# A change to a kernel

A Trainium2 kernel in Tile. Each change is traced through the code before it is run; then its result is given, and at the end why.

## The inputs

From the reference program:

~~~python
D_MODEL = 1024
BATCH = 1
SEQ = 256
DEPTH = 2
N_BRANCH = 4
HEAD_DIM = 64
BRANCH_WIDTH = D_MODEL // N_BRANCH
N_HEADS = BRANCH_WIDTH // HEAD_DIM
NORM_EPS = 1e-6
RW_DECAY_LORA = 64
RW_AAA_LORA = 64
RW_GATE_LORA = 128
RW_DECAY_SCALE = 0.606531
RW_LN_EPS = 64e-5
SB_BLOCK = 128
RET_CHUNK = 128
RET_GN_EPS = 1e-5
ROPE_BASE = 10000.0
CONV_WIDTH = 31
CONV_LN_EPS = 1e-5
D_FF = 2816
N_EXPERTS = 8
TOP_K = 2
D_FF_EXPERT = 1408
MOE_BLOCK = 256
RW_IN = 3 * BRANCH_WIDTH + RW_DECAY_LORA + RW_AAA_LORA + RW_GATE_LORA
SB_IN = 3 * BRANCH_WIDTH
RET_IN = 4 * BRANCH_WIDTH
CONV_IN = 2 * BRANCH_WIDTH
N_IN = RW_IN + SB_IN + RET_IN + CONV_IN
MIX_SPLITS = [RW_IN, RW_IN + SB_IN, RW_IN + SB_IN + RET_IN]
RW_SPLITS = [BRANCH_WIDTH, 2 * BRANCH_WIDTH, 3 * BRANCH_WIDTH,
             3 * BRANCH_WIDTH + RW_DECAY_LORA, 3 * BRANCH_WIDTH + RW_DECAY_LORA + RW_AAA_LORA]
DEPTH_2 = 1
N_HEADS_2 = 8
N_KV_GROUPS = 2
GROUP_SIZE = N_HEADS_2 // N_KV_GROUPS
CMP_STRIDE = 16
def setup_inputs(seed=0):
    out = dict(first_inputs(seed))
    for name, value in second_inputs(seed + 1).items():
        if name != "x":
            out[name + "_2"] = value
    return out
def setup_inputs(seed=0):
    import zlib
    import numpy as np
    out = dict(_drawn_inputs(seed))
    spreads = {}
    factors = {'rw_w2': 3.013,
     'rw_k_k': 15.136,
     'rw_ln_b': 8.0,
     'sb_q_norm': 3.072,
     'sb_k_norm': 2.737,
     'conv_b': 7.087,
     'conv_ln_b': 8.0,
     'q_norm_gain_2': 8.0,
     'k_norm_gain_2': 8.0,
     'cmp_b1_2': 8.0,
     'lru_ba_2': 64.0,
     'lru_bx_2': 45.236,
     'rel_bias_2': 5.845}
    for name, (base, spread) in spreads.items():
        noise = np.random.default_rng([zlib.crc32(name.encode()), seed]).standard_normal(out[name].shape)
        drawn = base * np.exp(spread * noise) if base else spread * noise
        out[name] = __import__('jax').numpy.asarray(drawn.astype(out[name].dtype))
    for name, factor in factors.items():
        out[name] = (out[name] * factor).astype(out[name].dtype)
    return out
~~~

## The kernel

This version passes the check below. Parts that the changes do not touch are left out, as marked.

~~~python
import math
from contextlib import ExitStack
import numpy as np
import concourse.bass as bass
import concourse.tile as tile
from concourse import mybir
F32 = mybir.dt.float32
F32R = mybir.dt.float32r
I32 = mybir.dt.int32
AF = mybir.ActivationFunctionType
OP = mybir.AluOpType
AX = mybir.AxisListType
PSUM = bass.MemoryType.PSUM
DRAM = bass.MemoryType.DRAM
P = 128
T = 256
# ... lines 17 to 22 stand in the diff
_C = {}
def _constants():
    s = np.arange(P)[:, None]
    t = np.arange(P)[None, :]
    f = np.float32
    same = (s // 64) == (t // 64)
    lt = (s < t).astype(f)
    d = np.arange(P) % 64
    tt = np.arange(T)
    mix = {}
    mix["reset"] = np.broadcast_to((tt % 64 != 0).astype(f), (P, T))
    mix["mq"] = (same & (s <= t)).astype(f)
    mix["mk"] = (same & (s < t)).astype(f)
    mix["l1t"] = ((s // 2 == t // 2) & (t % 2 == 1) & (s % 2 == 0)).astype(f)
    for m in (2, 4, 8, 16, 32):
        mix[f"lv{m}"] = ((s // (2 * m) == t // (2 * m)) & ((s // m) % 2 == 1) & ((t // m) % 2 == 0)).astype(f)
    mix["id64"] = (np.arange(P)[:, None] % 64 == np.arange(64)[None, :]).astype(f)
    mix["ntri"] = np.where(s >= t, -1.0, 0.0).astype(f)
    mix["lt"] = lt
    mix["neg"] = np.where(s < t, 0.0, NEG).astype(f)
    perm = np.zeros((P, P), f)
    perm[np.arange(P), (np.arange(P) // 64) * 64 + (d + 32) % 64] = 1.0
    mix["perm"] = perm
    inv = (10000.0 ** (-np.arange(0, 64, 2, dtype=np.float64) / 64)).astype(f)
    ang = (tt[None, :].astype(f) * inv[d % 32][:, None]).astype(np.float64)
    mix["cos"] = np.cos(ang).astype(f)
    mix["sin"] = (np.sin(ang) * np.where(d < 32, -1.0, 1.0)[:, None]).astype(f)
    mix["le"] = (s <= t).astype(f)
    lg = np.log(1.0 - 2.0 ** (-5.0 - np.arange(4)))
    pos = np.arange(2)[None, :, None] * P + np.arange(P)[:, None, None]
    mix["gs"] = (np.exp(-pos * lg) * 0.125).reshape(P, 8)
    mix["gt"] = np.exp(pos * lg).reshape(P, 8)
# ... lines 55 to 68 stand in the diff
            o += v.shape[1]
        res[g] = np.ascontiguousarray(np.concatenate([np.asarray(v, f) for v in blocks.values()], axis=1))
    dist = 255 - np.arange(384)
    n = np.maximum(dist, 0)
    nf = np.maximum(n, 1).astype(f)
    large = 16 + (np.log(nf / f(16)) / f(math.log(128 / 16)) * f(16)).astype(np.int32)
    large = np.minimum(large, 31)
    bucket = np.where(n < 16, n, large)
    line = np.zeros((33, 384), f)
# ... lines 78 to 85 left out
def build(tc, I, out, dbg=None, upto=99):
    nc = tc.nc
    V, S, G = nc.vector, nc.scalar, nc.gpsimd
    dma = nc.sync.dma_start
    es = ExitStack()
    nosync = mybir.DependencyInfo(mybir.DependencyClass.NoSync, mybir.DependencyReason.DATA)
    def dump(name, ap):
        if dbg is not None and name in dbg:
            nc.gpsimd.dma_start(out=dbg[name], in_=ap)
    cp = es.enter_context(tc.tile_pool(name="cp", bufs=1))
    wp = es.enter_context(tc.tile_pool(name="wp", bufs=4))
    pp = es.enter_context(tc.tile_pool(name="pp", bufs=4, space=PSUM))
    dp = es.enter_context(tc.tile_pool(name="dp", bufs=1, space=DRAM))
    rec = [None]
    class Recorded:
        def __getattr__(self, name):
            def call(*a, **k):
                i = getattr(nc.tensor, name)(*a, **k)
                if rec[0] is not None:
                    rec[0].append(i)
                return i
            return call
    TE = Recorded()
    def behind_fill(chain, fill, places):
        for c, f in places:
# ... lines 111 to 116 stand in the diff
        if chain:
            k = id(b)
            if k in last_in and last_in[k][0] is b:
                tc.add_manual_dep(i.ins, last_in[k][1].ins.name, nosync, reason="bank order")
            last_in[k] = (b, i)
        return i
    ap_ = es.enter_context(tc.tile_pool(name="acts", bufs=1))
    ctile = {}
    late = {}
    def cload(g, pool, eng):
        ctile[g] = pool.tile(list(_CONST[g].shape), F32, name=g)
        eng.dma_start(out=ctile[g], in_=I[g])
    def C(k):
        g, o, n = _C[k]
        return ctile[g][:, o:o + n]
# ... lines 132 to 137 left out
    def loaded_rows(pool, items, name, eng, hold=lambda i: i):
        n = sum(r for _, _, r in items)
        rows = pool.tile([P, P], F32, name=name + "r", tag=name + "r", bufs=1)
        if n < P:
            hold(V.memset(rows, 0.0))
        o, where = 0, {}
        for key, src, r in items:
            where[key] = (o, r)
            if src.shape[-1] == 64:
                for hf in range(2):
                    eng.dma_start(out=rows[o:o + r, hf * 64:hf * 64 + 64], in_=src)
            else:
                eng.dma_start(out=rows[o:o + r, :], in_=src)
            o += r
        return rows, n, where, name
    def turned_columns(loaded, hold=lambda i: i):
        rows, n, where, name = loaded
# ... lines 155 to 157 left out
        hold(V.tensor_copy(out=cols[:, 0], in_=ps[:, :n]))
# ... lines 159 to 165 left out
        S.copy(out=hi, in_=src)
        V.tensor_sub(out=lo, in0=src, in1=hi)
    def wsplit(raw, k, n, perm=False):
        with tc.high_priority(offset=HP[0]):
            return wsplit_(raw, k, n, perm)
    HP = [0, 0]
    more = {"pool": None, "raw": 0, "split": 0, "few": 0, "lead": 0}
    turn = {"raw": 0, "split": 0}
    lead = {"n": 0, "ops": (), "hold": (), "late": None}
    behind = []
    def slot(kind, shapes):
# ... lines 177 to 180 left out
        at = min(more["lead"], own)
        if t_ < at or t_ >= at + 3:
            t_ -= 3 * (t_ >= at)
            return [more["pool"].tile(sh, dt, name=nm, tag=f"{nm}x{t_}", bufs=1) for nm, sh, dt in shapes]
        return [wp.tile(sh, dt, name=nm, tag=nm, bufs=3) for nm, sh, dt in shapes]
    def spare(pool, raw, split_, lead=0):
        more.update(pool=pool, raw=raw, split=split_, few=0, lead=lead)
        turn.update(raw=0, split=0)
    def wsplit_(raw, k, n, perm):
# ... lines 190 to 200 left out
        else:
            a = S.copy(out=h, in_=raw)
            i = V.tensor_sub(out=o, in0=raw, in1=h)
            if lead["n"]:
                lead["n"] -= 1
                if lead["late"] and not lead["n"]:
                    tc.add_manual_dep(i.ins, lead["late"].ins.name, nosync, reason="choice first")
                for x, y in zip((a, i), lead["ops"]):
                    tc.add_manual_dep(x.ins, y.ins.name, nosync, reason="activations first")
                for r in lead["hold"]:
                    tc.add_manual_dep(r.ins, i.ins.name, nosync, reason="first half first")
                lead["hold"] = ()
            if behind:
                tc.add_manual_dep(i.ins, behind.pop().ins.name, nosync, reason="norm first")
        return h, o
    def wload(src, k, n, rows=False, pinned=False):
        with tc.high_priority(offset=HP[1]):
            return wload_(src, k, n, rows, pinned)
    def wload_(src, k, n, rows, pinned):
# ... lines 220 to 227 left out
        elif rows:
# ... lines 229 to 235 left out
    def wstream(W, c0, cn, K, perm=False, rows=False, raw=None, pre=None):
        if raw is not None:
# ... lines 238 to 241 left out
        for k0 in range(0, K, per):
            kn = min(per, K - k0)
            rs = slice(k0 * P, (k0 + kn) * P)
            src = [W[rs, a:a + w] for a, w in c0] if isinstance(c0, list) else W[rs, c0:c0 + cn]
            raw = pre.pop(0) if pre else wload(src, kn, cn, rows)
# ... lines 247 to 249 left out
                h, o = wsplit(raw[:, k1:k1 + ks], ks, cn, perm)
                yield k0 + k1, ks, h, o
    def dense(W, c0, cn, K, act, jobs, perm=False, rows=False, raw=None, pre=None):
        kth = lambda a, kc: a[kc // 2][:, kc % 2] if isinstance(a, list) else a[:, kc]
        res, regions = [], []
        cur, used = None, 512
# ... lines 256 to 262 stand in the diff
                used += T
            else:
# ... lines 265 to 271 stand in the diff
                    used += n
                res.append((cur, aps))
        first = {}
        for k0, ks, h, o in wstream(W, c0, cn, K, perm, rows, raw, pre):
            for kk in range(ks):
                kc = k0 + kk
                ah, al = kth(act[0], kc), kth(act[1], kc)
                for b, isfirst, kind, off, n, ap, j in regions:
                    if kind == "T":
                        ps = ((h[:, kk, off:off + n], ah), (h[:, kk, off:off + n], al), (o[:, kk, off:off + n], ah))
                    else:
                        x0, x1 = ah[:, j * P:(j + 1) * P], al[:, j * P:(j + 1) * P]
                        ps = ((x0, h[:, kk, off:off + n]), (x0, o[:, kk, off:off + n]), (x1, h[:, kk, off:off + n]))
                    for q, (a, m) in enumerate(ps):
                        st = kc == 0 and q == 0
                        i = TE.matmul(ap, a, m, start=st and isfirst, stop=kc == K - 1 and q == 2, skip_group_check=True)
                        if st:
                            if isfirst:
                                first[id(b)] = i
                            else:
                                tc.add_manual_dep(i.ins, first[id(b)].ins.name, nosync, reason="bank order")
        return [r[1] for r in res], [r[0] for r in res]
    def inv_sqrt(pool, sums, n, mul, add, nm):
        st = pool.tile([P, 2, n], F32, name=nm, tag=nm, bufs=2)
        if mul is None:
# ... lines 297 to 299 left out
        G.tensor_tensor(out=st[:, 1], in0=st[:, 0], in1=mhalf.to_broadcast([P, n]), op=OP.pow)
        return st[:, 1]
    def tok_scale(pool, sq, ns, mul, add, nm):
        b_ = bank()
        for q, x in enumerate(sq):
            for j in range(2):
                mm(b_, b_[:, j:j + 1], x[:, j * P:(j + 1) * P], ones[:, 0:1], start=q == 0 and j == 0, stop=q == ns - 1, chain=q == 0)
# ... lines 307 to 310 left out
        V.tensor_copy(out=rb, in_=r.unsqueeze(2).to_broadcast([P, 2, P]))
        b_ = bank()
# ... lines 313 to 316 left out
        b_ = bank()
# ... lines 318 to 328 left out
        V.tensor_copy(out=rb[:w, :nt].rearrange("p a h d -> p (a h) d"), in_=r[:w].unsqueeze(2).to_broadcast([w, 2 * nt, 64]))
        b_ = bank()
# ... lines 331 to 333 left out
    def norm(gain, pool, tag, bufs, room=(), ahead=400, halves=False):
        early = [], []
        sums = None
        for q in range(4):
# ... lines 338 to 344 left out
            with tc.high_priority(offset=ahead):
                sq = room[q] if room else pool.tile([P, 2, T], F32, name="nsq", tag=tag, bufs=bufs)
# ... lines 347 to 350 left out
            if halves and q == 1:
                for r in late["residuals"][2:]:
                    tc.add_manual_dep(r.ins, i2.ins.name, nosync, reason="first half first")
# ... lines 354 to 356 left out
        with tc.high_priority(offset=ahead):
            rs = tok_scale(ap_, [sums[:, 0], sums[:, 1]], 2, 1.0 / D, 1e-6, "nrm")
            rsb = ap_.tile([P, T], F32, name="nrsb", tag="nrsb")
            S.copy(out=rsb, in_=rs)
        def finish():
            for q in range(4):
                hf = room[q] if room else pool.tile([P, 2, T], F32, name="nhf", tag=tag, bufs=bufs)
                for c in range(2):
                    k = 2 * q + c
                    V.scalar_tensor_tensor(hf[:, c], xT[:, k], gain[:, k:k + 1], rsb, op0=OP.mult, op1=OP.mult)
                split(hf, hh[:, 2 * q:2 * q + 2], hl[:, 2 * q:2 * q + 2])
        late.update(early=early, rsb=rsb[:, None, :].to_broadcast([P, 2, T]), finish=finish)
        return hh, hl
    def ln_rows(mp, y, eps_v, nm):
        st = mp.tile([P, 4, 8], F32, name=nm + "st")
        V.tensor_reduce(out=st[:, 0], in_=y, axis=AX.X, op=OP.add)
        V.tensor_scalar(st[:, 0], st[:, 0], -1.0 / 64, None, op0=OP.mult)
        V.tensor_tensor(out=y, in0=y, in1=st[:, 0].unsqueeze(2).to_broadcast([P, 8, 64]), op=OP.add)
        sq = mp.tile([P, 8, 64], F32, name=nm + "sq", tag="lnsq")
        S.activation(out=sq, in_=y, func=AF.Square)
        V.tensor_reduce(out=st[:, 1], in_=sq, axis=AX.X, op=OP.add)
        r = inv_sqrt(mp, st[:, 1], 8, 1.0 / 64, eps_v, nm + "is")
        V.tensor_tensor(out=y, in0=y, in1=r.unsqueeze(2).to_broadcast([P, 8, 64]), op=OP.mult)
    def bc_rows(mp, src, n, nm):
        t_ = mp.tile([P, n], F32, name=nm)
        nc.gpsimd.dma_start(out=t_, in_=bass.AP(tensor=src.tensor, offset=src.offset, ap=[[0, P], [1, n]]))
        return t_
    fl = lambda a: a.rearrange("p a b -> p (a b)")
    TJ = [("T", 128 * c, 128) for c in range(4)]
    def run(g):
        for _ in g:
            pass
    def alternate(*gens):
        gens = list(gens)
        while gens:
            for g in list(gens):
                try:
                    next(g)
                except StopIteration:
                    gens.remove(g)
    def mix_layer(l):
        with ExitStack() as ls_:
            mg = ls_.enter_context(tc.tile_pool(name=f"mg{l}", bufs=1, reuse_waits="tile"))
            mp = ls_.enter_context(tc.tile_pool(name=f"mix{l}", bufs=1, reuse_waits="tile"))
# ... lines 401 to 406 stand in the diff
            cload("c_mix", mp, nc.sync if l == 0 else nc.gpsimd)
            wa = mp.tile([P, 256], F32, name="wa")
            nc.gpsimd.dma_start(out=wa[0:64], in_=I["rw_w2"][l])
            nc.gpsimd.dma_start(out=wa[64:128], in_=I["rw_a2"][l])
            g2 = mp.tile([P, 256], F32, name="g2")
# ... lines 412 to 417 left out
            for g in (1, 0):
                early = l == 1 and g == 1
                aps, bk = dense(W, g * 512, 512, KC, late["early"] if early else hact, TJ, pre=start["pre"][g] if l == 0 else None)
# ... lines 421 to 430 left out
                for c in range(4):
                    b = 4 * g + c
                    pt = pts[b // 2]
                    S.activation(out=pt[:, b % 2], in_=aps[c], func=AF.Copy, scale=omu[:, b:b + 1])
# ... lines 435 to 442 left out
            for b in range(2):
                S.activation(out=ls[:, b], in_=bw[:, b * T:(b + 1) * T], func=AF.Tanh, scale=0.5, bias=pc("w0", 1)[:, b:b + 1])
# ... lines 445 to 492 left out
            def solve(j):
# ... lines 494 to 515 left out
                for m in (2, 4, 8, 16, 32):
# ... lines 517 to 521 left out
                    r_ = t4("r_")
# ... lines 523 to 541 left out
                for c in range(2):
                    t0 = c * 64
                    b_ = bank()
                    for h in range(4):
                        b, r0 = h // 2, (h % 2) * 64
                        hs = slice(h * 64, (h + 1) * 64)
                        mm(b_, b_[r0:r0 + 64, b * 64:(b + 1) * 64], mu_[t0:t0 + 64, h, 0:64], br[t0:t0 + 64, j, hs], chain=True)
                    for b in range(2):
                        for lhs, rhs, s0 in ((br, mu_, True), (kr, vr, False)):
                            for par in range(2):
                                h, r0 = 2 * b + par, par * 64
                                hs = slice(h * 64, (h + 1) * 64)
# ... lines 554 to 637 left out
            def stick_in():
                _, bk = dense(W, 1024, 512, KC, hact, TJ)
# ... lines 640 to 642 left out
                _, bk = dense(W, 1536, 256, KC, hact, [("R", 0, 256)])
                S.copy(out=fl(svr), in_=bk[0])
            def conv_in():
                _, bk = dense(W, 2816, 512, KC, hact, TJ)
# ... lines 647 to 651 left out
            def retention_in():
                _, bk = dense(W, 1792, 512, KC, hact, TJ)
# ... lines 654 to 667 left out
            def big():
                return mg.tile([P, 512], F32, name="gth", tag="gth", bufs=13)
            def stick():
                gq = mp.tile([P, 1], F32, name="gq")
                V.tensor_scalar(gq, pc("sq"), 0.125, None, op0=OP.mult)
                for src, g_, tg in ((sq_, gq, "kk"), (sk_, pc("sk"), "bt")):
                    sq = tmp([P, 2, T], "ssq", tg)
# ... lines 675 to 694 left out
                with tc.high_priority(offset=1000):
                    for tm in sps:
                        lns.append(S.activation(out=tm, in_=tm, func=AF.Ln, bias=1.0))
                        tc.add_manual_dep(lns[-1].ins, e.ins.name, nosync, reason="one table")
                obs = []
                for hp in range(2):
                    for h in (2 * hp, 2 * hp + 1):
# ... lines 702 to 709 left out
                        tc.add_manual_dep(e.ins, lns[-1].ins.name, nosync, reason="one table")
# ... lines 711 to 726 left out
            def retention():
# ... lines 728 to 737 left out
                V.tensor_tensor(out=vv, in0=vv, in1=C("gs").unsqueeze(2).to_broadcast([P, 8, 64]), op=OP.mult)
                o = big().rearrange("p (a b) -> p a b", b=64)
                for hp in range(2):
# ... lines 741 to 751 left out
                    for par in range(2):
                        h, sc = 2 * hp + par, scs[par]
                        hs = slice(h * 64, (h + 1) * 64)
# ... lines 755 to 809 left out
            def gates(i):
                ths = []
                for g in range(2):
                    _, gb = dense(I["w_gate"][l, i], g * 512, 512, KC, hact, TJ)
                    for c in range(2):
                        th = mg.tile([P, 512], F32, name="gth", tag="gth", bufs=13)
                        S.activation(out=th, in_=gb[2 * c], func=AF.Tanh, scale=0.5)
                        ths.append(th)
                return ths
            def outputs(i, ths=None, merged=None):
                raw = wload(I["w_branch"][l, i], 2, 1024)
                res = []
                for g in range(2):
                    _, bb = dense(None, 0, 512, 2, branch[i], TJ, raw=raw[:, :, g * 512:(g + 1) * 512])
                    for c in range(2):
                        if ths is None:
                            res.append(mg.tile([P, 512], F32, name="gth", tag="gth", bufs=13))
# ... lines 827 to 830 left out
                        if merged is not None:
# ... lines 832 to 836 left out
            rec[0] = None
            behind_fill(chain, filler, BEHIND)
# ... lines 839 to 844 left out
            for g in range(2):
                _, gb = dense(I["w_gate"][l, 0], g * 512, 512, KC, hact, TJ)
                if g:
                    HP[0], HP[1] = 0, 0
                for c in range(2):
                    q = 2 * g + c
                    th = mg.tile([P, 512], F32, name="gth", tag="gth", bufs=13)
                    S.activation(out=th, in_=gb[2 * c], func=AF.Tanh, scale=0.5)
                    V.scalar_tensor_tensor(th, th, 1.0, raw0[q], op0=OP.add, op1=OP.mult)
# ... lines 854 to 863 stand in the diff
        late["residuals"] = (late.get("residuals", []) + [i])[-4:]
    def late_loads(pool):
        rows = loaded_rows(pool, [("cw", I["conv_w_2"].rearrange("k (a b) -> (k a) b", b=P), 16)]
                      + [(k, I[nm].rearrange("(a b) -> a b", b=P), 4) for k, nm in
                         (("cb", "conv_b_2"), ("ba", "lru_ba_2"), ("bx", "lru_bx_2"), ("lam", "lru_lambda_2"))]
                      + [("qn", I["q_norm_gain_2"].rearrange("(a b) -> a b", a=1), 1), ("kn", I["k_norm_gain_2"], 3),
# ... lines 870 to 876 left out
        return rows, rb, lin
    def late_constants(pool, loaded):
        rows, rb, lin = loaded
        pc2 = turned_columns(rows, pin)
        spl = cp.tile([P, 4], F32, name="spl")
        l1 = pool.tile([P, 4, 4], F32, name="l1")
        S.activation(out=l1[:, 0], in_=pc2("lam"), func=AF.Abs)
        S.activation(out=l1[:, 0], in_=l1[:, 0], func=AF.Exp, scale=-1.0)
        V.tensor_scalar(l1[:, 1], l1[:, 0], 2.0, None, op0=OP.add)
        V.reciprocal(out=l1[:, 1], in_=l1[:, 1])
        V.tensor_tensor(out=l1[:, 0], in0=l1[:, 0], in1=l1[:, 1], op=OP.mult)
        V.tensor_tensor(out=l1[:, 1], in0=l1[:, 0], in1=l1[:, 0], op=OP.mult)
# ... lines 889 to 892 left out
        V.tensor_tensor(out=l1[:, 2], in0=l1[:, 2], in1=l1[:, 0], op=OP.mult)
# ... lines 894 to 896 left out
        pin(V.tensor_copy(out=rbb, in_=rb.unsqueeze(2).to_broadcast([33, 8, P])))
        lines = dp.tile([P, 8, 384], F32, name="lines")
        late.update(pc2=pc2, spl=spl, lines=lines)
# ... lines 900 to 916 left out
    def nsa_qkv(np_, W, hact):
# ... lines 918 to 924 left out
        V.tensor_tensor(out=ck, in0=bk[0].rearrange("p (a b) -> p a b", b=T), in1=late["rsb"], op=OP.mult)
        V.tensor_tensor(out=k2[:, 0], in0=a2, in1=late["rsb"][:, 0], op=OP.mult)
# ... lines 927 to 929 left out
        (a0, a1), _ = dense(W, [(1024, 256), (1792, 24)], 280, KC, late["early"], [("T", 0, 128), ("R", 128, 152)])
        late["finish"]()
        V.tensor_tensor(out=k2[:, 1], in0=a0, in1=late["rsb"][:, 0], op=OP.mult)
# ... lines 933 to 938 left out
        V.tensor_scalar(brg, brg, 0.25, 0.25, op0=OP.mult, op1=OP.add)
        _, bk = dense(W, 0, 512, KC, hact, tj, perm=True)
# ... lines 941 to 943 left out
    def silu_gate(np_, W, c0, hact, name, perm):
        fl = lambda a: a.rearrange("p a b -> p (a b)")
        _, bk = dense(W, c0, 512, KC, hact, TJ, perm=perm)
# ... lines 947 to 952 left out
    def head_norm(np_, src, n, gains, mul):
        sq = np_.tile([P, 512], F32, name="hnsq", tag="hnsq", bufs=2)
        S.activation(out=sq[:, :n], in_=src, func=AF.Square)
# ... lines 956 to 958 left out
    def nsa(np_, q, k2, vs, ck, brg, bias, ncw2):
# ... lines 960 to 1024 left out
        for j in range(2):
            js = slice(j * P, (j + 1) * P)
            n = 7 if j == 0 else 15
            off = (P if j == 0 else 0) + 31
# ... lines 1029 to 1058 left out
            off = 0 if j else P
            pts = []
            for s_ in range(2):
                K_ = nk * P
                per = 512 // K_
                pt_ = np_.tile([P, 2, 8, P], F32, name="npt", tag=f"npt{s_}")
# ... lines 1065 to 1131 left out
        V.scalar_tensor_tensor(ri, ri, 1.0, uc, op0=OP.add, op1=OP.mult)
        a2 = np_.tile([P, 4, T], F32, name="la2", tag="lu")
        S.activation(out=a2, in_=ra, func=AF.Exp, scale=2.0)
        tn = np_.tile([P, 4, T], F32, name="ltn", tag="lbd")
        S.activation(out=tn, in_=ra, func=AF.Tanh, scale=-1.0)
        S.activation(out=ra, in_=ra, func=AF.Exp)
        V.scalar_tensor_tensor(tn, a2, 1.0, tn, op0=OP.add, op1=OP.mult)
        S.activation(out=tn, in_=tn, func=AF.Sqrt, scale=0.0625)
        V.tensor_tensor(out=ri, in0=ri, in1=tn, op=OP.mult)
# ... lines 1141 to 1144 left out
    def second():
        W = I["w_in_2"]
        with ExitStack() as ss_:
            gp = ss_.enter_context(tc.tile_pool(name="sg2", bufs=1, reuse_waits="tile"))
            np_ = ss_.enter_context(tc.tile_pool(name="nsa", bufs=1, reuse_waits="tile"))
# ... lines 1150 to 1165 left out
            box = {}
            def keep(k, g):
                box[k] = yield from g
            lg = keep("b", lru(np_, W, hact))
# ... lines 1170 to 1178 left out
            yb = box["b"]
# ... lines 1180 to 1189 left out
            for key, goff in (("b", 3864), ("a", 2840)):
                gate[key] = []
                for g in range(2):
                    _, gb = dense(W, goff + g * 512, 512, KC, hact, TJ)
# ... lines 1194 to 1198 left out
            behind_fill(chain, filler, BEHIND_2)
            mh = ap_.tile([P, KC, T], F32R, name="mh2", tag="acth", bufs=1)
            ml = ap_.tile([P, KC, T], F32R, name="ml2", tag="actl", bufs=1)
            for key, wname, act in (("b", "w_proj_b_2", (ybh, ybl)), ("a", "w_proj_a_2", (yah, yal))):
                for g in range(2):
                    _, bb = dense(I[wname], g * 512, 512, 4, act, TJ, rows=(key == "a"))
# ... lines 1205 to 1213 left out
            for j in range(2):
                for hf in range(2):
                    b_ = bank()
                    for c in range(4):
                        TE.transpose(b_[:, c * P:(c + 1) * P], xT[:, hf * 4 + c, j * P:(j + 1) * P], ident)
                    S.copy(out=xr[:, j, hf * 512:(hf + 1) * 512], in_=b_)
            ov = out[0].rearrange("(j p) d -> p j d", p=P)
            for g in range(2):
                (a0,), _ = dense(I["w_out_2"], g * 512, 512, KC, (mh, ml), [("R", 0, 512)])
# ... lines 1223 to 1226 left out
    def moe(gain):
        with ExitStack() as fs:
            fp = fs.enter_context(tc.tile_pool(name="moe", bufs=1, reuse_waits="tile"))
            own = 6, 2
            spare(fp, *own, 3)
            FE = 1408
            w13 = I["moe_w1"][0], I["moe_w3"][0]
            pre = [], []
            for n in range(own[0] + 2):
# ... lines 1236 to 1268 stand in the diff
                S.copy(out=part, in_=lg[:, :T])
                b_ = bank("mm")
                for j in range(2):
                    mm(b_, b_[:, j * 16:(j + 1) * 16], part[:, j * P:(j + 1) * P], C("mfold"))
                lv = b_[:, :32].rearrange("p (j c) -> p j c", c=16)
                L0, L1 = lv[:, :, 0:8], fp.tile([P, 2, 8], F32, name="L1")
                bc8 = lambda a: a.unsqueeze(2).to_broadcast([P, 2, 8])
                hot = fp.tile([P, 2, 2, 8], F32, name="hot")
                mx = fp.tile([P, 2, 2], F32, name="mx")
                t1 = fp.tile([P, 2, 8], F32, name="t1")
                ix = fp.tile([P, 2], F32, name="ix")
                for q, L in enumerate((L0, L1)):
                    V.tensor_reduce(out=mx[:, q], in_=L, axis=AX.X, op=OP.max)
                    V.tensor_tensor(out=t1, in0=L, in1=bc8(mx[:, q]), op=OP.is_equal)
                    V.tensor_tensor(out=t1, in0=t1, in1=io8, op=OP.mult)
                    V.tensor_reduce(out=ix, in_=t1, axis=AX.X, op=OP.min)
                    V.tensor_tensor(out=hot[:, q], in0=io8, in1=bc8(ix), op=OP.is_equal)
                    if q == 0:
                        V.scalar_tensor_tensor(L1, hot[:, q], -3e38, L0, op0=OP.mult, op1=OP.add)
                        rs = inv_sqrt(fp, lv[:, :, 8], 2, 1.0 / D, 1e-6, "mrs")
                msk = fp.tile([P, 2, 8], F32, name="msk")
                picked = V.tensor_tensor(out=msk, in0=hot[:, 0], in1=hot[:, 1], op=OP.add)
                b_ = bank("mm")
                m16 = msk.rearrange("p a b -> p (a b)")
                mm(b_, b_[:, 0:16], C("mlt"), m16, stop=False, chain=True)
                mm(b_, b_[:, 8:16], ones, msk[:, 0], start=False, chain=True)
                mm(b_, b_[:, 16:32], ones, m16, start=False, chain=True)
                pos = fp.tile([P, 2, 8], F32, name="pos")
# ... lines 1297 to 1316 stand in the diff
                V.tensor_scalar(ix, g12[:, 1], 1.0, None, op0=OP.add)
                V.reciprocal(out=g12[:, 0], in_=ix)
                V.tensor_tensor(out=g12[:, 1], in0=g12[:, 1], in1=g12[:, 0], op=OP.mult)
                V.tensor_tensor(out=gate, in0=hot[:, 0], in1=bc8(g12[:, 0]), op=OP.mult)
                V.tensor_tensor(out=t1, in0=hot[:, 1], in1=bc8(g12[:, 1]), op=OP.mult)
                V.tensor_tensor(out=gate, in0=gate, in1=t1, op=OP.add)
                V.tensor_scalar(gate, gate, 0.5, None, op0=OP.mult)
            def gather(e0, off, box, both=False):
                Q = fp.tile([P, 2, 2, P], F32R, name="Q", tag="Q")
                at = pos[:, :, e0:e0 + 2]
                if off:
                    pe_ = fp.tile([P, 2, 2], F32, name="pe_", tag="pe_", bufs=2)
                    V.tensor_scalar(pe_, at, float(-off), None, op0=OP.add)
                    at = pe_
                late["Q"] = V.tensor_tensor(out=Q, in0=C("iota")[:, None, None, :].to_broadcast([P, 2, 2, P]), in1=at.unsqueeze(3).to_broadcast([P, 2, 2, P]), op=OP.is_equal)
                pieces = [(q, x) for q in range(4) for x in range(2)]
                for q, x in sorted(pieces, key=lambda p: p[1]) if both else pieces:
                    b_ = bank()
                    for c in range(2):
                        kc = q * 2 + c
                        for j in range(2):
                            mm(b_, b_[:, c * T:(c + 1) * T], hr[x][:, j, kc * P:(kc + 1) * P], Q[:, j].rearrange("p a b -> p (a b)"), start=j == 0, stop=j == 1, chain=True)
                    dst = xg[:, x, 2 * q:2 * q + 2].rearrange("p k e t -> p (k e t)")
                    if both and x:
                        V.tensor_copy(out=dst, in_=b_)
                    else:
                        S.copy(out=dst, in_=b_)
                    yield
                Qf = Q.bitcast(F32)
                b_ = bank()
# ... lines 1347 to 1364 stand in the diff
                turned = []
                def turn_(c0, cn, th):
                    b_ = bank()
                    nb = cn // P
                    for c in range(nb):
                        TE.transpose(b_[:, c * P:(c + 1) * P], th[:, c * P:(c + 1) * P], ident)
                    f0 = c0 // P
                    split(b_[:, :cn].rearrange("p (a b) -> p a b", b=P), uh[:, f0:f0 + nb], ul[:, f0:f0 + nb])
                for c0 in range(0, FE, 512):
                    cn = min(512, FE - c0)
                    ((a_,),), _ = dense(w13[0][e], c0, cn, KC, xge, [("S", 0, cn)], pre=pre[0])
                    th = fp.tile([P, 512], F32, name="mth", tag="mth", bufs=3)
                    S.activation(out=th[:, :cn], in_=a_, func=AF.Tanh, scale=0.5)
                    V.scalar_tensor_tensor(th[:, :cn], th[:, :cn], 1.0, a_, op0=OP.add, op1=OP.mult)
                    if c0 == 0 and between:
                        between()
                    if turned:
                        turn_(*turned.pop())
# ... lines 1383 to 1389 stand in the diff
                    for kk in range(ks):
                        kc = k0 + kk
                        for hf in range(2):
                            cs = slice(hf * 512, (hf + 1) * 512)
                            for q, (x_, m_) in enumerate(((uh[:, kc], h[:, kk, cs]), (uh[:, kc], o[:, kk, cs]), (ul[:, kc], h[:, kk, cs]))):
# ... lines 1395 to 1400 stand in the diff
                    S.activation(out=y[:, 0, hs], in_=yb[hf], func=AF.Copy, scale=gs)
                    V.scalar_tensor_tensor(y[:, 1, hs], yb[hf], gs, y[:, 0, hs], op0=OP.mult, op1=OP.subtract)
                return y
            def scatter(parts):
                if not parts:
                    return
                for q in range(4):
                    b_ = bank()
                    for c in range(2):
                        cs = slice((2 * q + c) * P, (2 * q + c + 1) * P)
                        ps = [(y[:, x, cs], pt_) for y, pt_ in parts for x in range(2)]
                        for n, (y_, pt_) in enumerate(ps):
# ... lines 1413 to 1421 stand in the diff
                ready, steps = [], None
                if i == 0 or e == 7:
                    ready, pending = pending, []
# ... lines 1425 to 1448 stand in the diff
    ones = cp.tile([P, P], F32, name="ones")
    V.memset(ones, 1.0)
    smallc = cp.tile([P, 8], F32, name="smallc")
    V.memset(smallc, -0.5)
    mhalf = smallc[:, 0:1]
    xT = cp.tile([P, KC, T], F32, name="xT")
    start = {}
    def rows_turned(src, q):
        ps = bank()
        for c in range(2):
            for j in range(2):
                k = (2 * q + c) * P
                TE.transpose(ps[:, c * T + j * P:c * T + (j + 1) * P], src[j][k // 512][:, k % 512:k % 512 + P], ident)
        return ps
    def first_norm(mg, mp):
        half = lambda: [[mg.tile([P, 512], F32, name="gth", tag="gth", bufs=13) for _ in range(2)] for _ in range(2)]
        x_rows, h_rows = half(), half()
# ... lines 1466 to 1468 left out
        grows = loaded_rows(mp, [("nm", r128(I["norm_mix"]), 16), ("nf", r128(I["norm_ffn"]), 16),
                                 ("ng", I["norm_gain_2"].rearrange("(a b) -> a b", b=P), 8)], "pcg", nc.scalar)
        start["pre"] = {1: [wload(I["w_in"][0, k * P:(k + 4) * P, 512:1024], 4, 512) for k in (0, 4)],
# ... lines 1472 to 1476 left out
        V.tensor_tensor(out=xs[:, 0], in0=xs[:, 0], in1=xs[:, 1], op=OP.add)
        rs = inv_sqrt(mp, xs[:, 0], 2, 1.0 / D, 1e-6, "xis")
        for a in range(2):
            for j in range(2):
                i = V.tensor_scalar(h_rows[j][a], x_rows[j][a], rs[:, j:j + 1], None, op0=OP.mult)
        behind.append(i)
        start["gains"] = turned_columns(grows)
        hh, hl = ap_.tile([P, KC, T], F32R, name="hh", tag="acth", bufs=1), ap_.tile([P, KC, T], F32R, name="hl", tag="actl", bufs=1)
# ... lines 1485 to 1502 left out
    gains = lambda *a: start["gains"](*a)
    for l in range(2):
# ... lines 1505 to 1509 left out
        if l == 0:
            with ExitStack() as fs:
                fp = fs.enter_context(tc.tile_pool(name="ffn", bufs=2, reuse_waits="tile"))
# ... lines 1513 to 1515 left out
                first = {}
                F = 2816
                def down(f0, uh, ul):
                    for k0, ks, h, o in wstream(I["ffn_w2"][0][f0 * P:(f0 + 2) * P], 0, 1024, 2):
                        for kk in range(ks):
                            kc = f0 + k0 + kk
                            a0, a1 = uh[:, k0 + kk], ul[:, k0 + kk]
                            for b in range(KC):
                                acc = accs[b // 2][:, (b % 2) * T:(b % 2 + 1) * T]
                                cs = slice(b * P, (b + 1) * P)
                                for q, (x_, m_) in enumerate(((h[:, kk, cs], a0), (h[:, kk, cs], a1), (o[:, kk, cs], a0))):
# ... lines 1527 to 1530 left out
                                    elif st:
                                        tc.add_manual_dep(i.ins, first[b // 2].ins.name, nosync, reason="bank order")
                ready = []
                for g0 in range(0, F, 512):
                    cn = min(512, F - g0)
                    jobs = [("T", 128 * c, 128) for c in range(cn // P)]
                    _, ba = dense(I["ffn_w1"][0], g0, cn, KC, hact if g0 else late["early"], jobs)
# ... lines 1538 to 1551 left out
                    ready = []
                    _, bb = dense(I["ffn_w3"][0], g0, cn, KC, hact, jobs)
# ... lines 1554 to 1603 left out
~~~

## The check

Each version is built for the chip and then run in the instruction-level simulator with its race detector on. The run must end, and the outputs must be finite and agree with the reference within bounds. A version can fail by a data race, a semaphore race, a deadlock, NaN or inf, wrong values, a read of memory that it has not written, or a refusal by the build. The simulator fills memory that was never written with NaN and refuses most reads of bytes that still belong to an earlier tile. Tile gives a tile its slot at its first write; tiles of one tag take their slots in the order in which the code first writes them, while other ready work may be reordered; a deadlock over slots is found when the kernel is built.

## Change 1, to the kernel above

~~~diff
--- before.py
+++ after.py
@@ -17,6 +17,7 @@
 LL = (0, 512)
 BEHIND = ((386, 47), (390, 56), (406, 164), (416, 177), (670, 277), (676, 302), (684, 311), (688, 366), (700, 411))
 BEHIND_2 = ((124, 139), (170, 192), (180, 241), (186, 288), (248, 476), (260, 530))
+BEHIND_1 = ((0, 40),)
 D = 1024
 KC = 8
 NEG = -1e30
@@ -55,14 +56,15 @@
     ident = {"ident": (s == t), "bones": same}
     moe = {"mlt": lt, "iota": np.broadcast_to(np.arange(P, dtype=f), (P, P)),
            "io8": np.broadcast_to(np.tile(np.arange(8, dtype=f) - 8.0, 2), (P, 16)),
-           "mfold": np.arange(P)[:, None] % 32 == np.arange(16)[None, :], "col8": np.broadcast_to(np.arange(32) == 8, (P, 32))}
+           "mfold": np.arange(P)[:, None] % 32 == np.arange(16)[None, :]}
+    col = {"col8": np.broadcast_to(np.arange(32) == 8, (P, 32))}
     cm = np.zeros((P, 2, 16))
     for j in range(2):
         for c in range(15):
             cm[:, j, c] = (128 * j + np.arange(P) - (16 * c + 31)) >= 0
     nsa = {"cmask": cm.reshape(P, 32), "fold": np.arange(P)[:, None] % 32 == np.arange(32)[None, :]}
     res = {}
-    for g, blocks in (("c_id", ident), ("c_mix", mix), ("c_moe", moe), ("c_nsa", nsa)):
+    for g, blocks in (("c_id", ident), ("c_mix", mix), ("c_moe", moe), ("c_col", col), ("c_nsa", nsa)):
         o = 0
         for k, v in blocks.items():
             _C[k] = (g, o, v.shape[1])
@@ -111,6 +113,7 @@
             tc.add_manual_dep(chain[c].ins, fill[f].ins.name, nosync, reason="filled")
     def bank(tag="mx"):
         return pp.tile([P, 512], F32, name=tag, tag=tag, bufs=4)
+    into = ["mm"]
     last_in = {}
     def mm(b, ap, lhsT, rhs, start=True, stop=True, chain=False):
         i = TE.matmul(ap, lhsT, rhs, start=start, stop=stop, skip_group_check=True)
@@ -256,7 +259,7 @@
         for kind, off, n in jobs:
             if kind == "T":
                 if used + T > 512:
-                    cur, used = bank("mm"), 0
+                    cur, used = bank(into[0]), 0
                 ap = cur[:n, used:used + T]
                 regions.append((cur, used == 0, kind, off, n, ap, 0))
                 res.append((cur, ap))
@@ -265,7 +268,7 @@
                 aps = []
                 for j in range(2 if kind == "R" else 1):
                     if used + n > 512 or n == 512:
-                        cur, used = bank("mm"), 0
+                        cur, used = bank(into[0]), 0
                     ap = cur[:, used:used + n]
                     regions.append((cur, used == 0, kind, off, n, ap, j))
                     aps.append(ap)
@@ -401,6 +404,8 @@
             W = I["w_in"][l]
             pc = lambda k, half=0: start["pcd" if k == "dw" else "pcv"](k, l, 2, half)
             branch = {}
+            if l == 1:
+                router(mp)
             tmp = lambda shape, nm, tag: mp.tile(shape, F32, name=nm, tag=tag)
             t2 = lambda nm, tag=None: mp.tile([P, 2, T], F32, name=nm, tag=tag or nm)
             hact = first_norm(mg, mp) if l == 0 else norm(gains("nm", l, 2), mg, "gth", 13)
@@ -854,10 +859,41 @@
                     V.tensor_tensor(out=th, in0=merged[q], in1=th, op=OP.add)
                     split(th.rearrange("p (a b) -> p a b", b=T), mh[q], ml[q])
             for g in range(2):
+                if g and l == 1:
+                    rec[0] = chain = []
+                    late["routed"] = r_ = {"lg": bank("mm"), "rows": [[bank()] for _ in range(2)]}
+                    half = [mg.tile([P, 512], F32, name="gth", tag="gth", bufs=13) for _ in range(4)]
+                    routed(r_, 0, [x.rearrange("p (a b) -> p a b", b=T) for x in half])
+                    rec[0] = filler = []
                 _, bb = dense(I["w_out"][l], g * 512, 512, KC, (mh, ml), TJ)
+                if rec[0] is not None:
+                    rec[0] = None
+                    behind_fill(chain, filler, BEHIND_1)
                 for c in range(2):
                     residual(bb[2 * c], 4 * g + 2 * c)
             dump(f"xm{l}", xT)
+    def router(pool):
+        late["rt"] = rt = pool.tile([P, KC, 32], F32, name="rt")
+        G.memset(rt, 0.0)
+        nc.gpsimd.dma_start(out=rt[:, :, 0:8], in_=I["router"][0].rearrange("(k p) e -> p k e", p=P))
+        cload("c_col", pool, nc.gpsimd)
+    def routed(r_, hf, tiles):
+        lg, rows, rt = r_["lg"], r_["rows"], late["rt"]
+        gain = gains("nf", 1, 2)
+        hT, sq = tiles[:2], tiles[2:]
+        for q in range(2):
+            for c in range(2):
+                k = 4 * hf + 2 * q + c
+                S.activation(out=hT[q][:, c], in_=xT[:, k], func=AF.Copy, scale=gain[:, k:k + 1])
+            V.tensor_tensor(out=sq[q], in0=xT[:, 4 * hf + 2 * q:4 * hf + 2 * q + 2], in1=xT[:, 4 * hf + 2 * q:4 * hf + 2 * q + 2], op=OP.mult)
+            for c in range(2):
+                k = 4 * hf + 2 * q + c
+                for r, lhs, rhs in ((k % 4, rt[:, k], hT[q][:, c]), ((k + 2) % 4, C("col8"), sq[q][:, c])):
+                    mm(lg, lg[r * 32:r * 32 + 32, :T], lhs, rhs, start=k < 2, stop=k > 5, chain=True)
+        for q in range(2):
+            for c in range(2):
+                for j in range(2):
+                    TE.transpose(rows[j][hf][:, (2 * q + c) * P:(2 * q + c + 1) * P], hT[q][:, c, j * P:(j + 1) * P], ident)
     def residual(aps_banks, c2):
         xv = fl(xT[:, c2:c2 + 2])
         i = V.scalar_tensor_tensor(xv, aps_banks, 0.5, xv, op0=OP.mult, op1=OP.add)
@@ -1236,33 +1272,15 @@
                 c0, x, k = n // 4 * 512, n // 2 % 2, n % 2 * 4
                 pre[x].append(wload(w13[x][0, k * P:(k + 4) * P, c0:c0 + 512], 4, 512, pinned=True))
             xg = fp.tile([P, 2, KC, 2, P], F32R, name="xg")
-            hT = fp.tile([P, KC, T], F32, name="hT", tag="y", bufs=2)
+            hT = fp.tile([P, 4, T], F32, name="hT", tag="y", bufs=2)
             cload("c_moe", fp, nc.gpsimd)
-            rt = fp.tile([P, KC, 32], F32, name="rt")
-            G.memset(rt, 0.0)
-            nc.gpsimd.dma_start(out=rt[:, :, 0:8], in_=I["router"][0].rearrange("(k p) e -> p k e", p=P))
-            msq = [fp.tile([P, 2, T], F32, name="msq", tag="mth", bufs=3) for _ in range(3)]
+            router(fp)
             mu = fp.tile([P, 2, 11, P], F32R, name="mu")
             hr = [ap_.tile([P, 2, D], F32R, name=f"hr{x}", tag=t_, bufs=1) for x, t_ in enumerate(("acth", "actl"))]
-            lg = bank("mm")
-            rows = [[bank() for _ in range(2)] for _ in range(2)]
-            for q in range(4):
-                for c in range(2):
-                    k = 2 * q + c
-                    S.activation(out=hT[:, k], in_=xT[:, k], func=AF.Copy, scale=gain[:, k:k + 1])
-                sq = msq.pop() if msq else fp.tile([P, 2, T], F32, name="msq", tag="mth", bufs=3)
-                i = V.tensor_tensor(out=sq, in0=xT[:, 2 * q:2 * q + 2], in1=xT[:, 2 * q:2 * q + 2], op=OP.mult)
-                if q == 1:
-                    for r in late["residuals"][2:]:
-                        tc.add_manual_dep(r.ins, i.ins.name, nosync, reason="first half first")
-                for c in range(2):
-                    k = 2 * q + c
-                    for r, lhs, rhs in ((k % 4, rt[:, k], hT[:, k]), ((k + 2) % 4, C("col8"), sq[:, c])):
-                        mm(lg, lg[r * 32:r * 32 + 32, :T], lhs, rhs, start=k < 2, stop=k > 5, chain=True)
-                for c in range(2):
-                    k = 2 * q + c
-                    for j in range(2):
-                        TE.transpose(rows[j][k // 4][:, k % 4 * P:(k % 4 + 1) * P], hT[:, k, j * P:(j + 1) * P], ident)
+            lg, rows = late["routed"]["lg"], late["routed"]["rows"]
+            for x in rows:
+                x.append(bank())
+            routed(late["routed"], 1, [hT[:, 2 * q:2 * q + 2] for q in range(2)] + [fp.tile([P, 2, T], F32, name="msq", tag="mth", bufs=3) for _ in range(2)])
             io8 = C("io8").rearrange("p (a b) -> p a b", b=8)
             with tc.high_priority(offset=400):
                 part = fp.tile([P, T], F32, name="part")
@@ -1297,20 +1315,22 @@
                 V.scalar_tensor_tensor(pos, b_[:, 0:16].rearrange("p (a b) -> p a b", b=8), 1.0, msk, op0=OP.add, op1=OP.mult)
                 V.tensor_scalar(pos, pos, 1.0, None, op0=OP.subtract)
                 cnt = fp.tile([P, 2, 8], F32, name="cnt")
-                V.tensor_copy(out=cnt, in_=b_[:, 16:32].rearrange("p (a b) -> p a b", b=8))
-                V.tensor_tensor(out=cnt[:, 0], in0=cnt[:, 0], in1=cnt[:, 1], op=OP.add)
-                V.tensor_reduce(out=cnt[:, 1, 0:1], in_=cnt[:, 0], axis=AX.X, op=OP.max)
                 cnti = fp.tile([P, 1], I32, name="cnti")
-                V.tensor_copy(out=cnti, in_=cnt[:, 1, 0:1])
-                for j in range(2):
-                    for hf in range(2):
-                        hs = slice(hf * 512, (hf + 1) * 512)
+                counted = b_
+                lows = []
+                for hf in range(2):
+                    hs = slice(hf * 512, (hf + 1) * 512)
+                    for j in range(2):
                         S.activation(out=hr[0][:, j, hs], in_=rows[j][hf], func=AF.Copy, scale=rs[:, j:j + 1])
-                        i = V.scalar_tensor_tensor(hr[1][:, j, hs], rows[j][hf], rs[:, j:j + 1], hr[0][:, j, hs], op0=OP.mult, op1=OP.subtract)
-                        tc.add_manual_dep(i.ins, picked.ins.name, nosync, reason="choice first")
+                        lows.append(V.scalar_tensor_tensor(hr[1][:, j, hs], rows[j][hf], rs[:, j:j + 1], hr[0][:, j, hs], op0=OP.mult, op1=OP.subtract))
+                        tc.add_manual_dep(lows[-1].ins, picked.ins.name, nosync, reason="choice first")
             g12 = fp.tile([P, 2, 2], F32, name="g12")
             gate = fp.tile([P, 2, 8], F32, name="gate")
             def gates():
+                V.tensor_copy(out=cnt, in_=counted[:, 16:32].rearrange("p (a b) -> p a b", b=8))
+                V.tensor_tensor(out=cnt[:, 0], in0=cnt[:, 0], in1=cnt[:, 1], op=OP.add)
+                V.tensor_reduce(out=cnt[:, 1, 0:1], in_=cnt[:, 0], axis=AX.X, op=OP.max)
+                V.tensor_copy(out=cnti, in_=cnt[:, 1, 0:1])
                 V.tensor_sub(out=g12[:, 1], in0=mx[:, 1], in1=mx[:, 0])
                 V.tensor_tensor(out=g12[:, 1], in0=g12[:, 1], in1=rs, op=OP.mult)
                 S.activation(out=g12[:, 1], in_=g12[:, 1], func=AF.Exp)
@@ -1347,18 +1367,18 @@
                 for e in range(2):
                     for j in range(2):
                         TE.transpose(b_[:, e * T + j * P:e * T + (j + 1) * P], Qf[:, j, e], ident)
-                pt_ = fp.tile([P, 2, T], F32R, name="pt_", tag="pt_", bufs=2)
+                pt_ = fp.tile([P, 2, T], F32R, name="pt_", tag=f"pt_{off}", bufs=1 if off else 2)
                 S.copy(out=pt_.rearrange("p a b -> p (a b)"), in_=b_)
                 yield
                 b_ = bank()
                 for e in range(2):
                     for j in range(2):
                         mm(b_, b_[:, e:e + 1], Qf[:, j, e], gate[:, j, e0 + e:e0 + e + 1], start=j == 0, stop=j == 1, chain=True)
-                gs = fp.tile([P, 2], F32, name="gs", tag="gs", bufs=2)
+                gs = fp.tile([P, 2], F32, name="gs", tag=f"gs{off}", bufs=2)
                 V.tensor_copy(out=gs, in_=b_[:, 0:2])
                 box[:] = pt_, gs
                 yield
-            def ffn(e, gs, pre=(None, None), between=None, steps=None):
+            def ffn(e, gs, pre=(None, None), between=None, steps=None, other=None):
                 w2 = I["moe_w2"][0, e]
                 xge = xg[:, 0, :, e % 2], xg[:, 1, :, e % 2]
                 uh, ul = mu[:, 0], mu[:, 1]
@@ -1383,7 +1403,7 @@
                     ((c_,),), _ = dense(w13[1][e], c0, cn, KC, xge, [("S", 0, cn)], pre=pre[1])
                     V.tensor_tensor(out=th[:, :cn], in0=th[:, :cn], in1=c_, op=OP.mult)
                     turned.append((c0, cn, th))
-                yb = [bank(), bank()]
+                yb = [bank("mm" if other else "mx") for _ in range(2)]
                 for k0, ks, h, o in wstream(w2, 0, 1024, 11):
                     if k0 == 2:
                         turn_(*turned.pop())
@@ -1395,6 +1415,8 @@
                                 mm(None, yb[hf], x_, m_, start=kc == 0 and q == 0, stop=kc == 10 and q == 2)
                         if steps:
                             next(steps, None)
+                if other:
+                    other()
                 y = fp.tile([P, 2, D], F32R, name="y", tag="y", bufs=2)
                 for hf in range(2):
                     hs = slice(hf * 512, (hf + 1) * 512)
@@ -1413,9 +1435,30 @@
                             mm(b_, b_[:, c * T:(c + 1) * T], y_, pt_, start=n == 0, stop=n == len(ps) - 1, chain=True)
                     xv = xT[:, 2 * q:2 * q + 2].rearrange("p a b -> p (a b)")
                     V.tensor_tensor(out=xv, in0=b_, in1=xv, op=OP.add)
+            def beyond():
+                held = dict(more), dict(turn)
+                more["few"] = 1
+                with tc.If(full > P):
+                    into[0] = "mx"
+                    for e in range(8):
+                        if e % 2 == 0:
+                            box = []
+                            run(gather(e, P, box))
+                        y = ffn(e, box[1][:, e % 2:e % 2 + 1])
+                        scatter([(y, box[0][:, e % 2])])
+                into[0] = "mm"
+                more.update(held[0])
+                turn.update(held[1])
             now, nxt, pending = [], [], []
+            with tc.high_priority(offset=400):
+                first = gather(0, 0, now, True)
+                next(first)
+                for r in lows[1:]:
+                    tc.add_manual_dep(r.ins, late["Q"].ins.name, nosync, reason="slots first")
+                for _ in range(7):
+                    next(first)
             gates()
-            run(gather(0, 0, now, True))
+            run(first)
             lead.update(n=2, ops=(), hold=(), late=late["Q"])
             for e in range(8):
                 i = e % 2
@@ -1425,24 +1468,14 @@
                 if i and e < 7:
                     nxt = []
                     steps = gather(e + 1, 0, nxt)
-                y = ffn(e, now[1][:, i:i + 1], pre, lambda a=ready: scatter(a), steps)
+                if e == 7:
+                    full = nc.values_load(cnti[0:1, 0:1], min_val=0, max_val=T)
+                y = ffn(e, now[1][:, i:i + 1], pre, lambda a=ready: scatter(a), steps, beyond if e == 7 else None)
                 pending.append((y, now[0][:, i]))
                 if steps:
                     run(steps)
                     now = nxt
             scatter(pending)
-            full = nc.values_load(cnti[0:1, 0:1], min_val=0, max_val=T)
-            held = dict(more), dict(turn)
-            more["few"] = 1
-            with tc.If(full > P, preferred_fallthrough_block=False):
-                for e in range(8):
-                    if e % 2 == 0:
-                        box = []
-                        run(gather(e, P, box))
-                    y = ffn(e, box[1][:, e % 2:e % 2 + 1])
-                    scatter([(y, box[0][:, e % 2])])
-            more.update(held[0])
-            turn.update(held[1])
             spare(None, 0, 0)
     cload("c_id", cp, nc.sync)
     ident, bones = C("ident"), C("bones")
~~~

### Trace

1. Hunks in order.
- `BEHIND_1 = ((0, 40),)`: one new ordering pair.
- `col8` leaves `c_moe` for a new group `c_col`.
- `into = ["mm"]`, and two hunks in `dense`: its PSUM tag becomes `into[0]`.
- `router(mp)` at `l == 1`: `rt` and `c_col` in pool `mix1`.
- `w_out` loop, `g == 1, l == 1`: one `mm` bank `lg`, two `mx` banks, four `gth` tiles, `routed(r_, 0, ...)`, `behind_fill`.
- New `router` and `routed`.
- `moe`: `hT` shrinks to [P,4,T]; `router(fp)`; two more `mx` banks; `routed(..., 1, ...)`.
- The count moves into `gates()` and reads `counted`; the `hr` loops are swapped.
- Tags become `pt_{off}` and `gs{off}`.
- `ffn` gains `other`; `yb` takes tag `mm` when it is set.
- `beyond()` holds the `tc.If`; the first gather is cut after 8 yields.
- `values_load` moves to just before `ffn(7)`, and `beyond` into it.

2. Is `c_col` supplied? `res[g]` is filled for every group in the tuple, and `cload` reads `I[g]`. The lines joining `_CONST` to `I` are left out. Both `router` calls write `rt` (memset, then DMA into columns 0:8) and replace `ctile["c_col"]` before the matching `routed` reads them. Half 0 uses the `mix1` copies and half 1 the `moe` copies, so no tile is read after its pool closes.

3. Does half 0 read a finished `xT`? Trip g=0 calls `residual(bb[0], 0)` and `residual(bb[2], 2)`, which write `xT[:, 0:4]`. `routed` with `hf=0` reads k=0..3 after them in code order. Half 1 reads k=4..7 after the g=1 residuals. `gains("nf", 1, 2)` has the form of `gains("nm", l, 2)` with l=1; the original `gain` argument is set in lines left out.

4. Accumulation in `lg`. k=0 starts rows 0 and 2; k=1 starts rows 1 and 3; k=2 adds to rows 2 and 0; k=3 to 3 and 1; k=4..7 repeat the cycle, with stop at k=6,7. The Trainium skill, PSUM page, states that a starting matmul clears bits only in its bank and the quadrants it writes, and that two live groups in one bank and quadrant cannot both start. Each quadrant gets one start here. `lg` stays live between the halves, so no other tile takes that bank and its bits survive. `chain=True` with `last_in` keyed on the same object orders half 1 behind half 0.

5. PSUM slots during the overlap. Tag `mm` has 4 slots. `dense` with four T jobs of 256 columns takes 2 banks. `lg` (1) + g=1 banks (2) = 3, and the g=0 banks are freed by residuals that precede all of this. Tag `mx`: `rows[0][0]` and `rows[1][0]` are held, `moe` adds two, total 4 of 4. Some lines between the layer and `moe` are left out. During routing `lg`, the fold bank and the count bank make 3 `mm`.

6. Can write order in `mm` deadlock against `BEHIND_1`? `lg` is the first `mm` tile written in code, by chain[0]. The g=1 banks come after it in the tag. `behind_fill` adds `tc.add_manual_dep(chain[c].ins, fill[f].ins.name, ...)`. By its other uses (`first[id(b)]`, `last_in[k]`), the first argument waits for the second. So chain[0], the k=0 matmul and first write of `lg`, goes behind fill[40].

The filler order: kc=0 issues 4 regions × 3 = 12 matmuls. fill[0] is the first write of bank A and fill[6] the first write of bank B. There are 96 in all, so index 40 exists, at kc=3. fill[40] accumulates into bank A (40−36=4, region 1), which needs A to hold its slot.

Tiles of one tag are first written in the order the code writes them, and the code writes `lg` before A and B. So fill[0] follows chain[0], fill[40] follows fill[0] through the accumulation in A, and chain[0] follows fill[40]. That is a cycle.

Test against the passing code: `BEHIND` and `BEHIND_2` also put earlier chain instructions behind later filler. There the printed chain code (`solve`, `stick`, `retention`) takes `bank()` with tag `mx`, while filler `dense` takes `mm`, so the tags differ and no order binds them. Here `"lg": bank("mm")` shares the tag with `into[0] == "mm"`. No printed line breaks the cycle: free slots do not help, since the constraint is order of first writes, not count.

7. `gth` slots. Four more tiles out of 13; the earlier `merged` and `th` tiles are consumed by the add and by `split` before `w_out`, so room returns without a wait on the new code.

8. First gather against four held `mx` rows. Its first bank needs a free `mx` slot. `rows[0][0]` is released by its copy and `lows[0]`, which is not tied to `Q`. `Q` is emitted before the first yield and needs only `pos`. `lows[1:]` wait for `Q`, then release the other rows. With `both`, the x=0 pieces come first and read `hr[0]`, written by ScalarE copies that need only `rs`. The slots drain without a cycle. `gates()` runs after 8 yields, before the `gate` matmuls that `run(first)` emits, so `gate` is written before it is read. `counted` is an `mm` bank held until `gates()`; no `dense` lies between.

9. `beyond` inside `ffn(7)`. `yb` holds two `mm` banks across the `If`. Inside, `dense` uses `mx`, the inner `yb` takes two `mx`, and `turn_` one more: 3 of 4. `pt_128` and `gs128` keep the outer `now` tiles apart. At e=7 `ready` is scattered in `between`, freeing tag `y`, and the outer `y` is created after `other()`. `xg` and `mu` are rewritten only after expert 7's matmuls are emitted. `cnti` is written in `gates()` before `values_load`. Space grows by one `pt_128` of 2 KiB while `hT` fits the 8 KiB `y` slot; the total cannot be formed.

10. Weighing. Steps 2 to 5 and 7 to 9 close on printed lines. Step 6 leaves a cycle between the `mm` write order and the pair `(0, 40)`. It exists on every schedule and concerns slot order, so the build should meet it before any simulation. The forecast is a deadlock found at build.

Verdict before the run: it deadlocks (chance of passing: 30 in 100).

### Result

The version deadlocked.

~~~text
DeadlockException: Deadlock detected!
Tile wh_8785 (needed by I-8787, InstTensorCopy from kernel.py::205) is waiting for a slot of tag 'wh' (without tag= or offset=, a tile's tag is its name) of pool 'wp' (bufs=3); all of that tag's slots are held by wh_8699, wh_8727, wh_8757.
If the tiles on a line above must be live at the same time, raise bufs= for their tag or give some of them another tag.
  line 1633, in kernel: with tile.TileContext(nc) as tc:
~~~

## Trying a fix

Step 6 names the fault. wh_8785 is likely the fourth split of the g=1 w_out stream; wh_8699, wh_8727 and wh_8757 stay held because its matmuls cannot start. The dense must write its mm banks before lg does, which keeps pair (0, 40) satisfiable.

~~~diff
--- before.py
+++ after.py
@@ -861,11 +861,12 @@
             for g in range(2):
                 if g and l == 1:
-                    rec[0] = chain = []
-                    late["routed"] = r_ = {"lg": bank("mm"), "rows": [[bank()] for _ in range(2)]}
-                    half = [mg.tile([P, 512], F32, name="gth", tag="gth", bufs=13) for _ in range(4)]
-                    routed(r_, 0, [x.rearrange("p (a b) -> p a b", b=T) for x in half])
                     rec[0] = filler = []
                 _, bb = dense(I["w_out"][l], g * 512, 512, KC, (mh, ml), TJ)
                 if rec[0] is not None:
+                    rec[0] = chain = []
+                    with tc.high_priority(offset=400):
+                        late["routed"] = r_ = {"lg": bank("mm"), "rows": [[bank()] for _ in range(2)]}
+                        half = [mg.tile([P, 512], F32, name="gth", tag="gth", bufs=13) for _ in range(4)]
+                        routed(r_, 0, [x.rearrange("p (a b) -> p a b", b=T) for x in half])
                     rec[0] = None
                     behind_fill(chain, filler, BEHIND_1)
~~~

The two filler banks are now first written before lg, so chain[0] behind fill[40] agrees with the slot order, and the raised priority lets routing enter mid-stream. lg may wait for a g=0 bank, which the earlier residuals free without it. The mm and mx counts stay within 4. The main risk is a second fault further on, in the moved If or the first gather. Chance of passing: 70 in 100.

The patched version passed the check.

The run confirms that the cycle is gone once `dense` writes first; the pair (0, 40) stays. It does not show that routing enters mid-stream, and the raised priority was not tested alone; nothing ran on a chip. The patch cures the fault. "The dense must write its mm banks before lg does" is too strong: another tag for `lg` would also break this cycle (not run). The `wh` reading rests on left-out lines.

## Why change 1 failed

The rule that decides comes from the check's own text: first writes within a tag follow code order, so a manual edge against that order closes a cycle however many slots are free. Before the change, the routing stood in `moe`, after the layer, and no printed manual edge put its first matmul behind the `w_out` matmuls.

On a chip. The build stops while the instructions are being ordered, so no program exists and nothing reaches a chip.

The trace in hindsight. Step 6 decided it, by the real cause. Its numbers hold: 12 matmuls per kc, 96 in all, fill[6] opens the second bank, fill[40] is kc=3, region 1, first bank. One clause is not borne out: "the printed chain code (`solve`, `stick`, `retention`) takes `bank()`". One `bank()` call is printed below `solve`, after left-out lines; none is printed in the other two, and what `chain` records there is left out.

Step 10 is wrong that steps 2 to 5 and 7 to 9 "close on printed lines": steps 2, 3, 5 and 7 rested partly on left-out lines, and step 9 formed no space total. Its "Space grows by one `pt_128` of 2 KiB" is short: `gs128` also gets two slots of its own, and `router(mp)` adds `rt` (1 KiB per partition) and `c_col` (128 bytes) to pool `mix1`.

The trace did not foresee the report landing on tag `wh`. It named no second fault; the patched version keeps the code of steps 2, 4, 8 and 9, and the check passed with it.

To carry over. When a manual edge puts instructions that stand earlier in the code behind later ones, check whether both groups first-write tiles of the same tag: the tag's write order plus the edge can form a cycle with slots still free. The tag named in the deadlock message may only be downstream of that cycle.
